# A change to a kernel

A Trainium2 kernel in Tile for eight cores. Each change is traced through the code before it is run; then its result is given, and at the end why.

## The inputs

From the reference program:

~~~python
D_MODEL = 1024
BATCH = 1
SEQ = 512
DEPTH = 2
CHUNK = 64
N_META = 16
META_PAD = CHUNK - N_META
N_A_LAYERS = DEPTH // 2
N_B_LAYERS = DEPTH - N_A_LAYERS
ROPE_THETA = 10000.0
NORM_EPS = 1e-6
NEG_INF = -1e30
RET_HEADS = 4
RET_QK_DIM = D_MODEL // RET_HEADS
RET_V_DIM = 2 * RET_QK_DIM
RET_QK_WIDTH = RET_HEADS * RET_QK_DIM
RET_VAL_WIDTH = RET_HEADS * RET_V_DIM
RET_IN_WIDTH = 2 * RET_QK_WIDTH + 2 * RET_VAL_WIDTH
SWA_HEAD_DIM = 64
SWA_Q_HEADS = D_MODEL // SWA_HEAD_DIM
SWA_KV_HEADS = 4
SWA_GROUP = SWA_Q_HEADS // SWA_KV_HEADS
SWA_WINDOW = 128
WINDOW_CHUNKS = SWA_WINDOW // CHUNK
KV_WIDTH = SWA_KV_HEADS * SWA_HEAD_DIM
N_GROUPS = 4
EXPERTS_PER_GROUP = 4
N_EXPERTS = N_GROUPS * EXPERTS_PER_GROUP
EXPERT_FF = 256
TOP_K_INNER = 2
kernel_name = "yoco_retention_swa_sink_hier_moe"
_drawn_inputs = setup_float32
def setup_float32(seed: int = 0) -> dict:
    key = jax.random.key(0)
    ks = jax.random.split(key, 24)
    f32 = jnp.float32
    def nrm(k, shape, fan_in):
        return jax.random.normal(k, shape, f32) * (fan_in ** -0.5)
    def gain(k, shape):
        return 1.0 + 0.02 * jax.random.normal(k, shape, f32)
    return {
        "x": jax.random.normal(ks[0], (BATCH, SEQ, D_MODEL), f32),
        "meta_tokens": jax.random.normal(ks[1], (N_META, D_MODEL), f32),
        "ret_norm": gain(ks[2], (N_A_LAYERS, D_MODEL)),
        "ret_w_in": nrm(ks[3], (N_A_LAYERS, D_MODEL, RET_IN_WIDTH), D_MODEL),
        "ret_w_out": nrm(ks[4], (N_A_LAYERS, RET_VAL_WIDTH, D_MODEL), RET_VAL_WIDTH),
        "kv_norm": gain(ks[5], (D_MODEL,)),
        "kv_w": nrm(ks[6], (D_MODEL, 2 * KV_WIDTH), D_MODEL),
        "kv_b": 0.02 * jax.random.normal(ks[7], (2 * KV_WIDTH,), f32),
        "swa_norm": gain(ks[8], (N_B_LAYERS, D_MODEL)),
        "swa_w_q": nrm(ks[9], (N_B_LAYERS, D_MODEL, SWA_Q_HEADS * SWA_HEAD_DIM), D_MODEL),
        "swa_b_q": 0.02 * jax.random.normal(ks[10], (N_B_LAYERS, SWA_Q_HEADS * SWA_HEAD_DIM), f32),
        "swa_sinks": 0.5 * jax.random.normal(ks[11], (N_B_LAYERS, SWA_Q_HEADS), f32),
        "swa_w_o": nrm(ks[12], (N_B_LAYERS, SWA_Q_HEADS * SWA_HEAD_DIM, D_MODEL), SWA_Q_HEADS * SWA_HEAD_DIM),
        "swa_b_o": 0.02 * jax.random.normal(ks[13], (N_B_LAYERS, D_MODEL), f32),
        "moe_norm": gain(ks[14], (DEPTH, D_MODEL)),
        "moe_w_group": nrm(ks[15], (DEPTH, D_MODEL, N_GROUPS), D_MODEL),
        "moe_w_router": nrm(ks[16], (DEPTH, D_MODEL, N_EXPERTS), D_MODEL),
        "moe_w_gate": nrm(ks[17], (DEPTH, N_EXPERTS, D_MODEL, EXPERT_FF), D_MODEL),
        "moe_w_up": nrm(ks[18], (DEPTH, N_EXPERTS, D_MODEL, EXPERT_FF), D_MODEL),
        "moe_w_down": nrm(ks[19], (DEPTH, N_EXPERTS, EXPERT_FF, D_MODEL), EXPERT_FF),
        "final_norm": gain(ks[20], (D_MODEL,)),
    }
def setup_float32(seed=0):
    import zlib
    import numpy as np
    out = dict(_drawn_inputs(seed))
    spreads = {}
    factors = {'kv_norm': 6.954,
     'swa_norm': 7.414,
     'swa_b_q': 5.684,
     'swa_sinks': 8.0,
     'final_norm': 8.7,
     'kv_b': 3.83,
     'swa_b_o': 8.0}
    for name, (base, spread) in spreads.items():
        noise = np.random.default_rng([zlib.crc32(name.encode()), seed]).standard_normal(out[name].shape)
        drawn = base * np.exp(spread * noise) if base else spread * noise
        out[name] = __import__('jax').numpy.asarray(drawn.astype(out[name].dtype))
    for name, factor in factors.items():
        out[name] = (out[name] * factor).astype(out[name].dtype)
    return out
def setup_inputs():
    return {k: jnp.asarray(v).astype(jnp.bfloat16) for k, v in setup_float32(0).items()}
~~~

## The kernel

This version passes the check below. Parts that the changes do not touch are left out, as marked.

~~~python
import contextlib
import numpy as np
import ml_dtypes
import concourse.bass as bass
from concourse import mybir
from concourse.kernels.custom_comms.operand import DstId, remote_transfer
from concourse.libnrt import (
    TRN2_NUM_CORES_PER_NODE,
    PhysicalAddress,
    get_dma_mask_from_physical,
    logical_to_physical_core_id,
)
DBG = {}
BF = mybir.dt.bfloat16
F16 = mybir.dt.float16
F32 = mybir.dt.float32
F32R = mybir.dt.float32r
AO = mybir.AluOpType
AF = mybir.ActivationFunctionType
AX = mybir.AxisListType
ALL = ("core_a", "core_b", "hbm")
GROUPS = [list(range(8))]
EPS = 1e-6
PAIR_ENGINES = 16
XO = (0, 128, 272, 400, 256)
def input_shard_spec():
    return {
        "moe_w_gate": (None, ALL, None, None),
        "moe_w_up": (None, ALL, None, None),
        "moe_w_down": (None, ALL, None, None),
    }
def _tables():
    pos = np.concatenate([16 + np.arange(512), np.arange(16)]).astype(np.float64)
    half = 128
    inv = 10000.0 ** (-np.arange(half) / half)
    ang = inv[:, None] * pos[None, :]
    cs0 = np.stack([np.cos(ang), np.sin(ang)], 1).astype(np.float32)
    cs0 = np.concatenate([cs0[:, :, 0:256], cs0[:, :, 512:528], cs0[:, :, 256:512]], 2)
    lg = np.log1p(-np.exp2(-5.0 - np.arange(4)))
    s = np.arange(128)[:, None]
    q = np.arange(512)[None, :]
    dec = np.stack([np.where(q >= s, np.exp(lg[h] * np.maximum(q - s, 0)), 0.0) for h in range(4)]) / 16.0
    sm = np.arange(16)[:, None]
    qp = pos[None, :]
    decm = np.stack([np.where(qp >= sm, np.exp(lg[h] * np.maximum(qp - sm, 0)), 0.0) for h in range(4)]) / 16.0
    inv1 = 10000.0 ** (-np.arange(32) / 32)
    inv1 = np.tile(inv1, 4)
    cs1 = []
    for c in range(8):
        p1 = np.concatenate([16 + 64 * c + np.arange(64), 2 * c + np.arange(2)])
        a1 = inv1[:, None] * p1[None, :]
        cs1.append(np.stack([np.cos(a1), np.sin(a1)], 1))
    cs1 = np.stack(cs1).astype(np.float32)
# ... lines 54 to 56 left out
def kernel(tc, ins, outs):
    nc = tc.nc
    out = outs[0]
    V, A, G, PE, SP = nc.vector, nc.scalar, nc.gpsimd, nc.tensor, nc.sync
# ... lines 61 to 72 left out
    def mm(o, l, r, st, sp, skip=False):
        PE.matmul(o, l, r, start=st, stop=sp, skip_group_check=skip)
    def coll(o, i, **kw):
        with tc.collective(replica_groups=GROUPS, shared_outs=[o], sems=1) as cc:
            (r,) = cc.sems
            inc = cc.remote_dma_broadcast_einops(o, i, remote_sem=r, **kw)
            cc.wait_inc(r, inc, acquire=[o])
    def coll2(outs_, ins_, **kw):
        with tc.collective(replica_groups=GROUPS, shared_outs=outs_, sems=len(outs_)) as cc:
            incs = [cc.remote_dma_broadcast_einops(o, i, remote_sem=r, **kw) for o, i, r in zip(outs_, ins_, cc.sems)]
            for o, r, inc in zip(outs_, cc.sems, incs):
                cc.wait_inc(r, inc, acquire=[o])
# ... lines 85 to 107 left out
    def dbg(name, ap):
        if name in DBG:
            SP.dma_start(out=DBG[name][:], in_=ap)
# ... lines 111 to 114 left out
    ):
        cur = []
        def bank(name, shape, dt=F32):
            return cur[-1].tile(shape, dt, name=name, tag="bank")
        nwarm = [0]
        def warm(n):
            nwarm[0] += 1
            ps = bank(f"warm{nwarm[0]}", [128, 512])
            for _ in range(n):
                tc.keep_in_program_order(PE.matmul(ps[:], wsrc[:, 0:128], wsrc[:], start=True, stop=True))
        def pin(ins):
            tc.keep_in_program_order(ins)
        def preload(func):
            tc.keep_in_program_order(nc.scalar.preload_act_table(func))
        wsrc = cp.tile([128, 512], BF, name="wsrc")
        V.memset(wsrc[:], 0.0)
        idb = cp.tile([128, 128], BF, name="idb")
        A.dma_start(out=idb[:], in_=t_idb[:, :])
        gr0 = cp.tile([8, 128], BF, name="gr0")
        A.dma_start(out=gr0[:], in_=ins["ret_norm"][0].rearrange("(k p) -> k p", p=128))
        idh = cp.tile([128, 128], F16, name="idh")
        graw = cp.tile([48, 128], BF, name="graw")
        gains = cp.tile([128, 7, 8], F32, name="gains")
        def gain(i, n, k0=0, k1=8):
            return gains[:, i, k0:k1].unsqueeze(2).to_broadcast([128, k1 - k0, n])
        ones_r = cp.tile([128, 128], F32R, name="ones_r")
        ones_f = cp.tile([128, 128], F32, name="ones_f")
        G.memset(ones_f[:], 1.0)
        G.tensor_scalar(out=ones_r[:], in0=ones_f[:], scalar1=1.0 / 512, scalar2=None, op0=AO.mult)
        epsc = cp.tile([128, 1], F32, name="epsc")
        G.memset(epsc[:], EPS)
        mean_b = cp.tile([128, 128], BF, name="mean_b")
        G.memset(mean_b[:], 1.0 / 1024)
        xo = cp.tile([66, 1024], BF, name="xo")
        h0T = cp.tile([128, 8, 66], F32, name="h0T", tag="hA")
        def moe_weights(i, es, after=None):
            ws = []
            for e in es:
                wg = wp.tile([128, 8, 256], BF, name=f"wg{i}{e}", tag=f"wg{e}")
                wu = wp.tile([128, 8, 256], BF, name=f"wu{i}{e}", tag=f"wu{e}")
                wd = wp.tile([128, 2, 1024], BF, name=f"wd{i}{e}", tag=f"wd{e}")
                if after is not None:
                    for w in (wg, wu, wd):
                        G.tensor_copy(w[0:1, 0, 0:1], after)
# ... lines 159 to 162 left out
            return ws
        def rsqrt(out, x):
            return A.activation(out=out, in_=x, func=AF.Abs_reciprocal_sqrt, bias=epsc[0 : x.shape[0], 0:1])
        def rms(out, x):
            return A.activation(out=out, in_=x, func=AF.Sqrt, bias=epsc[0 : x.shape[0], 0:1])
        wrs = [cp.tile([128, 8, 20], BF, name=f"wr{i}") for i in range(2)]
        wkvv = wp.tile([128, 8, 256], BF, name="wkvv")
        w1s = wp.tile([128, 4, 8, 256], BF, name="w1s", tag="w1")
        wk = wp.tile([128, 8, 256], BF, name="wk")
        wq = wp.tile([128, 8, 1024], BF, name="wq")
        def attention_operands(pool):
            kvb = cp.tile([1, 512], BF, name="kvb")
            SP.dma_start(out=kvb[:], in_=ins["kv_b"][:].unsqueeze(0))
            bq0 = pool.tile([1, 1024], BF, name="bq0")
            SP.dma_start(out=bq0[:], in_=ins["swa_b_q"][:, :])
            bk = cp.tile([1, 256], BF, name="bk")
            bq = cp.tile([1, 1024], BF, name="bq")
# ... lines 180 to 183 left out
            cs1 = cp.tile([128, 2, 66], F32, name="cs1")
            SP.dma_start(out=cs1[:], in_=t_cs1[bass.ds(pid, 1)].rearrange("a p c f -> (a p) c f"))
            mrow = cp.tile([128, 144], BF, name="mrow")
            SP.dma_start(out=mrow[:], in_=t_msk[bass.ds(pid, 1)].rearrange("a p f -> (a p) f"))
            sinkb = cp.tile([128, 8], BF, name="sinkb")
# ... lines 189 to 192 left out
        def raw_tile(name, i):
            return wp.tile([128, 2112], BF, name=name, tag=f"raw{i}")[:, 0:2048].rearrange("p (k f) -> p k f", k=8)
        class Tokens:
            def __init__(self, i, hT, n):
                self.i, self.hT, self.n = i, hT, n
                half = lambda name, h: cp.tile([128, 4, 66], F16, name=f"{name}{i}{h}", tag=f"{name}{h}")[:, :, 0:n]
                self.tT = [half("tT", h) for h in range(2)]
                self.tL = [half("tL", h) for h in range(2)]
                tt = [wp.tile([128, 2112], F16, name=f"TT{i}{h}", tag=f"raw{h}") for h in range(2)]
                w = 16 * n
                self.parts = ((0, 4), (4, 6), (6, 8))
                self.TT = [(tt[k0 // 4][:, 0 : 8 * (k1 - k0) * n] if k0 < 6 else tt[1][:, w : 2 * w]).rearrange("p (r k t) -> p r k t", r=8, k=k1 - k0) for k0, k1 in self.parts]
                self.tp = [self.tT[k0 // 4][:, k0 % 4 : k0 % 4 + k1 - k0, :] for k0, k1 in self.parts]
                self.sq = cp.tile([128, 8, 66], BF, name=f"sq{i}", tag="sq")[:, :, 0:n]
                self.st = None
            def scale(self, h):
                i, n, ks = self.i, self.n, slice(4 * h, 4 * h + 4)
                for (k0, k1), tp in zip(self.parts, self.tp):
                    if k0 // 4 == h:
                        pin(V.tensor_mul(tp, self.hT[:, k0:k1, 0:n], gain(1 + i, n, k0, k1)))
                A.activation(out=self.sq[:, ks, :], in_=self.hT[:, ks, 0:n], func=AF.Square)
            def low(self, h):
                for k in range(4):
                    kk = 4 * h + k
                    pin(V.scalar_tensor_tensor(out=self.tL[h][:, k, :], in0=self.hT[:, kk, 0 : self.n], scalar=gains[:, 1 + self.i, kk : kk + 1], in1=self.tT[h][:, k, :], op0=AO.mult, op1=AO.subtract))
            def stats(self, h):
                n = self.n
# ... lines 220 to 231 left out
        def load_raw(t, src):
            SP.dma_start(out=t, in_=src.rearrange("(k p) f -> p k f", p=128))
        def order_q(n, t):
            for h in range(2):
                V.tensor_copy(wq[:].rearrange("p k (h u n i) -> p k h u n i", h=2, u=4, n=4)[:, :, h, :, n, :], t.rearrange("p k (u h i) -> p k h u i", u=4, h=2)[:, :, h])
        with tc.sbuf_pool(name="ret", bufs=1) as rp:
            QX = rp.tile([128, 2, 4, 2, 256], F16, name="QX")
            QM = rp.tile([128, 4, 2, 16], F16, name="QM")
            VS = rp.tile([128, 2, 8], F32, name="VS")
            G.memset(VS[:], 0.0)
            vh = [rp.tile([128, 256], F16, name=f"vh{b}") for b in range(5)]
            vl = [rp.tile([128, 256], F16, name=f"vl{b}") for b in range(5)]
            sg = rp.tile([128, 2, 528], F32, name="sg")
            sdh = [rp.tile([128, 512 - 128 * b if b < 4 else 528], F16, name=f"sdh{b}") for b in range(5)]
            sdl = [rp.tile([128, 512 - 128 * b if b < 4 else 528], F16, name=f"sdl{b}") for b in range(5)]
            wo = rp.tile([128, 16, 1024], BF, name="wo")
# ... lines 248 to 255 left out
            ):
                cur.append(pj)
                win = ins["ret_w_in"][0]
                def wcols(off, k0=0, k1=8):
                    return win[128 * k0 : 128 * k1, bass.ds(off, 256)].rearrange("(k p) f -> p k f", p=128)
                xs = jp.tile([128, 4, 1024], BF, name="xs")
                xm = jp.tile([16, 1024], BF, name="xm")
                xv = ins["x"][0].rearrange("(b p) d -> p b d", p=128)
                wq_ = jp.tile([128, 8, 256], BF, name="wq_", tag="wr0")
                wk_ = jp.tile([128, 8, 256], BF, name="wk_", tag="wr1")
# ... lines 266 to 274 left out
                idf = jp.tile([128, 128], F32, name="idf")
                SP.dma_start(out=idf[:], in_=t_idf[:, :])
                csw = jp.tile([128, 2, 272], F32, name="csw")
# ... lines 278 to 282 left out
                dec = jp.tile([128, 512], F32, name="dec")
                SP.dma_start(out=dec[:], in_=t_dec[bass.ds(hd, 1)].rearrange("a p f -> (a p) f"))
                decm = jp.tile([16, 528], F32, name="decm")
# ... lines 286 to 296 left out
                XH = jp.tile([128, 8, 528], F16, name="XH")
                XL = jp.tile([128, 8, 528], F16, name="XL")
# ... lines 299 to 303 left out
                ss = jp.tile([128, 5], F32, name="ss")
                G.memset(ss[:], 1.0)
                pqk = [bank(f"pqk{j}", [128, 272]) for j in range(4)]
                for k in range(8):
                    sl = slice(128 * k, 128 * k + 128)
                    xt = xtp.tile([128, 528], BF, name=f"xt{k}", tag="xt")
                    for b in range(4):
                        PE.transpose(xt[:, XO[b] : XO[b] + 128], xs[:, b, sl], idb[:])
                    PE.transpose(xt[:, 256:272], xm[:, sl], idb[0:16, 0:16])
                    pin(A.activation(out=XH[:, k, :], in_=xt[:], func=AF.Identity, scale=gains[:, 0, k : k + 1]))
                    V.scalar_tensor_tensor(out=XL[:, k, :], in0=xt[:], scalar=gains[:, 0, k : k + 1], in1=XH[:, k, :], op0=AO.mult, op1=AO.subtract)
                    if k in (2, 4, 6, 7):
                        b = (2, 4, 6, 7).index(k)
                        pin(A.activation(out=junk[:, 0:1024], in_=xs[:, b, :], func=AF.Square, scale=1.0 / 32, accum_out=ss[:, b : b + 1]))
                pin(A.activation(out=junk[0:16, 0:1024], in_=xm[:], func=AF.Square, scale=1.0 / 32, accum_out=ss[0:16, 4:5]))
                win_ = bass.ds(hf * 256, 272)
                for k in range(8):
# ... lines 321 to 324 left out
                rtk = jp.tile([128, 5], F32, name="rtk")
                rms(rtk[:], ss[:])
                V.reciprocal(out=rtk[:], in_=rtk[:])
                rrep = jp.tile([128, 528], F32, name="rrep")
                prr = xtp.tile([128, 512], F32, name="prr", tag="xt")
                prm = xtp.tile([128, 16], F32, name="prm", tag="xt")
                for b in range(5):
                    n = 128 if b < 4 else 16
                    dg = jp.tile([128, 128], F32, name=f"dg{b}", tag=f"dg{b % 4}")
                    V.tensor_scalar(out=dg[0:n, 0:n], in0=idf[0:n, 0:n], scalar1=rtk[0:n, b : b + 1], scalar2=None, op0=AO.mult)
                    if b < 4:
                        mm(prr[:, 128 * b : 128 * b + 128], ones_f[:], dg[:], True, True)
                    else:
                        mm(prm[:], ones_f[0:16, :], dg[0:16, 0:16], True, True)
                A.copy(rrep[:, 0:256], prr[:, 0:256])
                A.copy(rrep[:, 256:272], prm[:])
                A.copy(rrep[:, 272:528], prr[:, 256:512])
                preload(AF.Silu)
                V.tensor_mul(csw[:], csw[:], rrep[:, win_].unsqueeze(1).to_broadcast([128, 2, 272]))
                x_, m_ = bass.ds(hf * 16, 256), bass.ds((1 - hf) * 256, 16)
                hx = bass.ds(hf, 1)
                for q in range(2):
                    f = jp.tile([128, 2, 272], F32, name=f"f{q}")
                    t = [jp.tile([128, 272], F32, name=f"t{q}{z}", tag="gx", bufs=2) for z in range(2)]
# ... lines 349 to 355 left out
                    for dst, src in ((lambda z: QX[:, hx, z, :, :].rearrange("p a m t -> p (a m) t"), f[:, :, x_]), (lambda z: QM[:, z, :, :], f[:, :, m_])):
                        A.copy(dst(2 * q), src)
                        V.tensor_sub(dst(2 * q + 1), src, dst(2 * q))
                pair_exchange(QX[:])
                vf = [jp.tile([128, 256], F32, name=f"vf{b}") for b in range(5)]
                for b in range(5):
                    n = 128 if b < 4 else 16
                    pv = bank(f"pv{b}", [128, 256])
                    for i, X in enumerate((XH, XL)):
                        for k in range(8):
                            mm(pv[0:n, :], X[:, k, XO[b] : XO[b] + n], wv_[:, k, :], i == 0 and k == 0, i == 1 and k == 7)
                    A.activation(out=vf[b][0:n, :], in_=pv[0:n, :], func=AF.Identity, scale=rtk[0:n, b : b + 1], accum_out=VS[0:n, hx, b : b + 1].rearrange("p a b -> p (a b)"))
                pair_exchange(VS[:])
                def after(x, *tiles):
                    for w in tiles:
                        G.tensor_copy(w[0:1, 0, 0:1], x)
# ... lines 372 to 379 left out
                def gproj(m):
                    for i, X in enumerate((XH, XL)):
                        for k in range(8):
                            for c in range(2):
                                mm(pg[m][c][:, 0 : 272 - 16 * c], wg_[:, k, m * 128 : m * 128 + 128], X[:, k, 272 * c : 272 + 256 * c], i == 0 and k == 0, i == 1 and k == 7)
                    for c in range(2):
                        w = 272 - 16 * c
                        gx = jp.tile([128, 272], F32, name=f"gx{m}{c}", tag="gx", bufs=2)
                        V.tensor_mul(gx[:, 0:w], pg[m][c][:, 0:w], rrep[:, 272 * c : 272 * c + w])
                        A.activation(out=sg[:, m, 256 * c : 256 * c + 256], in_=gx[:, 0:256], func=AF.Silu)
                        if c == 0:
                            A.activation(out=sg[:, m, 512:528], in_=gx[:, 256:272], func=AF.Silu)
                gproj(0)
                passes = [(kx, qx, m) for kx, qx in ((2, 0), (2, 1), (3, 0)) for m in range(2)]
                for b in (0, 1, 2, 3, 4):
                    n, w = (16, 512) if b == 4 else (128, 512 - 128 * b)
                    psc = bank(f"psc{b}", [128, w])
                    if b in (0, 4):
                        parts = [(slice(0, 512), lambda qx, m: QX[:, :, qx, m, :])]
                    elif b == 1:
                        parts = [(slice(0, 128), lambda qx, m: QX[:, 0, qx, m, 128:256]), (slice(128, 384), lambda qx, m: QX[:, 1, qx, m, :])]
                    else:
                        parts = [(slice(0, w), lambda qx, m, w=w: QX[:, 1, qx, m, 256 - w : 256])]
                    def keys(kx, m):
                        return QM[:, kx, m, :] if b == 4 else QX[:, b // 2, kx, m, (b % 2) * 128 : (b % 2) * 128 + 128]
                    for cols, qs in parts:
                        for j, (kx, qx, m) in enumerate(passes):
                            mm(psc[0:n, cols], keys(kx, m), qs(qx, m), j == 0, j == 5)
                    sf = jp.tile([128, 528], F32, name=f"sf{b}", tag="sf", bufs=2)
                    if b < 4:
                        V.tensor_mul(sf[:, 0:w], psc[:], dec[:, 0:w])
                    else:
                        psm = bank("psm", [16, 16])
                        for j, (kx, qx, m) in enumerate(passes):
# ... lines 414 to 416 left out
                        w = 528
                    A.copy(sdh[b][0:n, :], sf[0:n, 0:w])
                    V.tensor_sub(sdl[b][0:n, :], sf[0:n, 0:w], sdh[b][0:n, :])
                for n in range(4):
                    order_q(n, w1s[:, n])
                gproj(1)
                vm = jp.tile([128, 2, 8], F32, name="vm")
                V.tensor_add(vm[:, 0, :], VS[:, 0, :], VS[:, 1, :])
                V.tensor_scalar(out=vm[:, 0, :], in0=vm[:, 0, :], scalar1=1.0 / 512, scalar2=None, op0=AO.mult)
                V.tensor_scalar(out=vm[:, 1, :], in0=vm[:, 0, :], scalar1=-1.0, scalar2=None, op0=AO.mult)
                for b in (4, 0, 1, 2, 3):
                    n = 128 if b < 4 else 16
                    A.activation(out=vh[b][0:n, :], in_=vf[b][0:n, :], func=AF.Identity, bias=vm[0:n, 1, b : b + 1])
                    V.scalar_tensor_tensor(out=vl[b][0:n, :], in0=vf[b][0:n, :], scalar=vm[0:n, 0, b : b + 1], in1=vh[b][0:n, :], op0=AO.subtract, op1=AO.subtract)
                gp = xtp.tile([128, 48], BF, name="gp", tag="xt")
                PE.transpose(gp[:], graw[:], idb[0:48, 0:48])
# ... lines 433 to 435 left out
            with tc.sbuf_pool(name="post", bufs=1) as op:
                kvb, bk, bq, cs1, mrow, sinkb = attention_operands(op)
                y0 = op.tile([128, 8, 66], F32, name="y0")
                YS0 = op.tile([128, 8, 2, 66], F16, name="YS0")
                YS1 = op.tile([128, 8, 2, 66], F32, name="YS1")
                sqo = op.tile([128, 2, 528], F32R, name="sqo")
                pom = bank("pom", [128, 2, 16])
                for m in range(2):
# ... lines 444 to 448 left out
                    for z, (b, j) in enumerate(seq):
                        vx, sx = passes[j]
                        q0 = 0 if b == 4 else 128 * b
                        mm(po[:, q0:], vx[b][:, ms], sx[b][:, 0 : 512 - q0], z == 0, z == len(seq) - 1, skip=z not in (0, len(seq) - 1))
                    for j, (vx, sx) in enumerate(passes):
                        mm(pom[:, m, :], vx[4][:, ms], sx[4][:, 512:528], j == 0, j == 2)
                    y = y0[:] if m == 0 else YS1[:, :, 0, :]
                    V.tensor_mul(y[:, :, 0:64], po[:].rearrange("p (r t) -> p r t", t=64), sg[:, m, 0:512].rearrange("p (r t) -> p r t", t=64))
                    V.tensor_mul(y[:, :, 64:66], pom[:, m, :].rearrange("p (r t) -> p r t", t=2), sg[:, m, 512:528].rearrange("p (r t) -> p r t", t=2))
                    if m == 0:
                        A.copy(YS0[:, :, 0, :], y)
                        V.tensor_sub(YS0[:, :, 1, :], y, YS0[:, :, 0, :])
                    A.activation(out=sqo[:, m, 0:512], in_=po[:], func=AF.Square)
                    A.activation(out=sqo[:, m, 512:528], in_=pom[:, m, :], func=AF.Square)
                pss = bank("pss", [128, 512])
                pssm = bank("pssm", [128, 16])
                for m in range(2):
                    mm(pss[:], ones_r[:], sqo[:, m, 0:512], m == 0, m == 1)
                for m in range(2):
                    mm(pssm[:], ones_r[:], sqo[:, m, 512:528], m == 0, m == 1)
                A.copy(YS1[:, :, 1, 0:64], pss[:].rearrange("p (r t) -> p r t", t=64))
                V.tensor_copy(YS1[:, :, 1, 64:66], pssm[:].rearrange("p (r t) -> p r t", t=2))
                preload(AF.Sqrt)
                YR0 = op.tile([128, 8, 2, 66], F16, name="YR0")
                YR1 = op.tile([128, 8, 2, 66], F32, name="YR1")
# ... lines 474 to 481 left out
                h1T = cp.tile([128, 8, 66], F32, name="h1T", tag="hB")
                tok0 = Tokens(0, h1T, 66)
                rs = op.tile([128, 4, 66], F32, name="rs")
                yh = op.tile([128, 8, 66], F16, name="yh")
                yl = op.tile([128, 8, 66], F16, name="yl")
                phs = {(h, i): bank(f"ph{h}{i}", [128, 4, 66]) for i in range(2) for h in range(4)}
                def project(h, i, m):
                    for k in range(4):
                        for j in range(2):
                            r_ = 2 * h + j
                            w = wo[:, 2 * r_ + m, 512 * i + k * 128 : 512 * i + k * 128 + 128]
                            parts = (YR0[:, r_, 0, :], YR0[:, r_, 1, :]) if m == 0 else (yh[:, r_, :], yl[:, r_, :])
                            for z, y in enumerate(parts):
                                pin(PE.matmul(phs[h, i][:, k, :], w, y, start=(m, k, j, z) == (0, 0, 0, 0), stop=(m, j, z) == (1, 1, 1), skip_group_check=True))
# ... lines 496 to 500 left out
                for z in range(2):
                    rz, hz = slice(4 * z, 4 * z + 4), slice(2 * z, 2 * z + 2)
                    pin(A.copy(yh[:, rz, :], YR1[:, rz, 0, :]))
                    pin(G.tensor_sub(yl[:, rz, :], YR1[:, rz, 0, :], yh[:, rz, :]))
                    if z == 0:
# ... lines 506 to 508 left out
                for i in range(2):
                    c = slice(4 * i, 4 * i + 4)
                    pc = [op.tile([128, 4, 66], F32, name=f"pc{h}{i}", tag=f"pc{h}") for h in range(4)]
                    sa = op.tile([128, 4, 66], F32, name=f"sa{i}", tag="sa")
                    sb = op.tile([128, 4, 66], F32, name=f"sb{i}", tag="sb")
                    for h in range(4):
# ... lines 515 to 518 left out
                        if h == 0 or h == 1 and i == 0:
                            G.tensor_add(sa[:], pc[h][:], h0T[:, c, :] if h == 0 else sa[:])
                        if h == 2 and i == 1:
                            pin(V.tensor_add(sb[:], pc[1][:], pc[2][:]))
# ... lines 523 to 526 left out
                    pin(V.tensor_add(h1T[:, c, :], sb[:], pc[3][:]))
                    tok0.scale(i)
        dbg("h1T", h1T[:])
        def moe(i, tok, mw, hout, half_done=None, load_w1=None):
            hT, n, TT = tok.hT, tok.n, tok.TT
            nh = 2 if n * 8 > 512 else 1
            rk = 8 // nh
            with tc.sbuf_pool(name=f"moe{i}", bufs=1) as mp:
                coll2(TT, tok.tp, repeat="R p k t -> S p R k t")
                def up_banks(ix):
                    return [[bank(f"p{x}{ix}{c}", [128, rk, n]) for c in range(nh)] for x in "au"]
                def up_half(ix, banks, h):
                    e, sl = ix // 2, slice(ix % 2 * 128, ix % 2 * 128 + 128)
                    for w_, p_ in zip(mw[e][0:2], banks):
                        for k in range(4 * h, 4 * h + 4):
                            for c in range(nh):
                                p = max(j for j in range(3) if tok.parts[j][0] <= k)
                                mm(p_[c][:], w_[:, k, sl], TT[p][:, rk * c : rk * c + rk, k - tok.parts[p][0], :], k == 0, k == 7)
                tok.stats(0)
                warm(3 if i == 1 else 5)
                banks0 = up_banks(0)
                up_half(0, banks0, 0)
# ... lines 549 to 551 left out
                r = mp.tile([128, n], F32, name="r")
                rsqrt(r[:], tok.ms)
                rt = mp.tile([n, 1], F32, name="rt")
                rsqrt(rt[:], tok.mt[:, 0:1])
                preload(AF.Exp)
                RR = mp.tile([128, 8, n], F32, name="RR")
# ... lines 558 to 560 left out
                lg = mp.tile([n, 20], F32, name="lg")
                V.tensor_scalar(out=lg[:], in0=tok.lg, scalar1=rt[:, 0:1], scalar2=None, op0=AO.mult)
                sc = mp.tile([n, 16], F32, name="sc")
                V.tensor_reduce(out=sc[:, 0:1], in_=lg[:, 0:4], axis=AX.X, op=AO.max)
                V.tensor_scalar(out=sc[:, 1:2], in0=sc[:, 0:1], scalar1=-1.0, scalar2=None, op0=AO.mult)
                eg = mp.tile([n, 4], F32, name="eg")
                A.activation(out=eg[:], in_=lg[:, 0:4], func=AF.Exp, bias=sc[:, 1:2], accum_out=sc[:, 2:3])
                pen = mp.tile([n, 4], F32, name="pen")
                V.tensor_scalar(out=pen[:], in0=lg[:, 0:4], scalar1=sc[:, 0:1], scalar2=-1e30, op0=AO.is_lt, op1=AO.mult)
                el = mp.tile([n, 16], F32, name="el")
                V.tensor_add(el[:].rearrange("p (g e) -> p g e", e=4), lg[:, 4:20].rearrange("p (g e) -> p g e", e=4), pen[:].unsqueeze(2).to_broadcast([n, 4, 4]))
                t8 = mp.tile([n, 8], F32, name="t8")
                V.max(out=t8[:], in_=el[:])
                V.tensor_sub(sc[:, 4:5], t8[:, 1:2], t8[:, 0:1])
                A.activation(out=sc[:, 5:6], in_=sc[:, 4:5], func=AF.Exp)
                preload(AF.Silu)
                V.tensor_scalar(out=sc[:, 6:7], in0=sc[:, 5:6], scalar1=1.0, scalar2=sc[:, 2:3], op0=AO.add, op1=AO.mult)
                V.reciprocal(out=sc[:, 7:8], in_=sc[:, 6:7])
                V.tensor_mul(sc[:, 7:8], sc[:, 7:8], rt[:])
                V.tensor_mul(sc[:, 8:9], sc[:, 7:8], sc[:, 5:6])
                g1 = mp.tile([n, 16], F32, name="g1")
                g2 = mp.tile([n, 16], F32, name="g2")
                V.tensor_scalar(out=g1[:], in0=el[:], scalar1=t8[:, 0:1], scalar2=sc[:, 7:8], op0=AO.is_equal, op1=AO.mult)
                V.tensor_scalar(out=g2[:], in0=el[:], scalar1=t8[:, 1:2], scalar2=sc[:, 8:9], op0=AO.is_equal, op1=AO.mult)
                gt = mp.tile([n, 16], F16, name="gt")
                V.tensor_add(gt[:], g1[:], g2[:])
                hid = mp.tile([128, 4, 8, n], F16, name="hid")
                def keep(ix, ins):
                    if ix > 1:
                        pin(ins)
                GS = mp.tile([128, 16, n], F16, name="GS")
                GR = mp.tile([128, 8, 2, n], F16, name="GR")
                def replicate_gates():
                    for c0, c1 in ((0, 7), (7, 14), (14, 16)):
                        pgr = bank(f"pgr{c0}", [128, c1 - c0, n])
                        for e in range(c0, c1):
                            mm(pgr[:, e - c0, :], gt[:, e : e + 1].to_broadcast([n, 128]), idh[0:n, 0:n], True, True)
                        A.copy(GS[:, c0:c1, :], pgr[:])
                    coll(GR[:], GS[:].rearrange("p (s e) t -> p s e t", e=2), rearrange="R p S e t -> S p R e t")
                    if i == 0:
                        load_w1(GR)
                def up(ix):
                    e = ix // 2
                    if ix == 0:
                        pa, pu = banks0
                        up_half(0, banks0, 1)
                    else:
                        pa, pu = banks = up_banks(ix)
                        up_half(ix, banks, 0)
# ... lines 610 to 612 left out
                    for c in range(nh):
                        cr = slice(rk * c, rk * c + rk)
                        s_ = mp.tile([128, rk, n], F16, name=f"s{ix}{c}", tag="s_", bufs=2)
                        keep(ix, V.tensor_mul(s_[:], pa[c][:], RR[:, cr, :]))
                        s2 = mp.tile([128, rk, n], F16, name=f"s2{ix}{c}", tag="s2", bufs=2)
                        A.activation(out=s2[:], in_=s_[:], func=AF.Silu)
                        if ix > 1:
                            V.tensor_mul(s2[:], s2[:], GR[:, cr, e, :])
                        keep(ix, V.tensor_mul(hid[:, ix, cr, :], s2[:], pu[c][:]))
                def gates(ix):
                    for c in range(nh):
                        cr = slice(rk * c, rk * c + rk)
                        pin(V.tensor_mul(hid[:, ix, cr, :], hid[:, ix, cr, :], GR[:, cr, ix // 2, :]))
# ... lines 626 to 632 left out
                P0 = [mp.tile([128, 8, 4, n], F16, name=f"P0{h}") for h in range(2)]
                PR = [mp.tile([128, 8, 4, n], F16, name=f"PR{h}") for h in range(2)]
                groups = ((0, 1, 2), (3,), (4,), (5,), (6,), (7,)) if nh == 2 else ((0, 1, 2, 3), (4,), (5,), (6,), (7,))
                for ks in groups:
                    py = {(k, c): bank(f"py{k}{c}", [128, rk, n]) for k in ks for c in range(nh)}
# ... lines 638 to 642 left out
                    for k in ks:
                        for c in range(nh):
                            dst = P0[k // 4][:, rk * c : rk * c + rk, k % 4, :]
                            if (k + c) % 2:
                                V.tensor_copy(dst, py[k, c][:])
                            else:
                                A.copy(dst, py[k, c][:])
                    if ks[-1] % 4 == 3:
                        h = ks[-1] // 4
                        coll(PR[h][:], P0[h][:], rearrange="R p S k t -> S p R k t")
                for h in range(2):
                    pr = bank(f"pr{h}", [128, 4, n])
                    for r_ in range(8):
                        mm(pr[:], idh[:], PR[h][:, r_, :, :], r_ == 0, r_ == 7)
                    if i == 1 and h == 0:
                        warm(4)
                    V.tensor_add(hout[:, 4 * h : 4 * h + 4, :], pr[:], hT[:, 4 * h : 4 * h + 4, :])
                    if half_done is not None:
                        half_done(h)
        with tc.sbuf_pool(name="att", bufs=1) as ap:
            h2T = cp.tile([128, 8, 66], F32, name="h2T", tag="hA")
            hk = ap.tile([128, 8, 66], F16, name="hk")
            hq = ap.tile([128, 8, 64], F16, name="hq")
            pkv = bank("pkv", [128, 4, 66])
            sqa = ap.tile([128, 8, 66], BF, name="sqa")
            pms = bank("pms", [128, 66])
            pqs = [bank(f"pqa{z}", [128, 4, 64]) for z in range(2)]
            def kv_part(h):
                for k in range(4 * h, 4 * h + 4):
                    for j in range(4):
                        sl = slice(j * 128, j * 128 + 128)
                        mm(pkv[:, j, :], wk[:, k, sl] if j < 2 else wkvv[:, k, j * 128 - 256 : j * 128 - 128], hk[:, k, :], k == 0 and j == 0, False, skip=True)
            def q_part(z, h):
                for y, j in enumerate((2 * z, 2 * z + 1, 4 + 2 * z, 5 + 2 * z)):
                    for k in range(4 * h, 4 * h + 4):
                        pin(PE.matmul(pqs[z][:, y, :], wq[:, k, j * 128 : j * 128 + 128], hq[:, k, :], start=k == 0 and y == 0, stop=False, skip_group_check=True))
            def half_done(h):
                sl = slice(4 * h, 4 * h + 4)
                A.activation(out=sqa[:, sl, :], in_=h2T[:, sl, :], func=AF.Square)
                V.tensor_mul(hk[:, sl, :], h2T[:, sl, :], gain(3, 66, 4 * h, 4 * h + 4))
                V.tensor_mul(hq[:, sl, :], h2T[:, sl, 0:64], gain(4, 64, 4 * h, 4 * h + 4))
                if h == 1:
                    q_part(0, 0)
                    q_part(1, 0)
                for k in range(4 * h, 4 * h + 4):
                    mm(pms[:], mean_b[:], sqa[:, k, :], k == 0, k == 7)
                kv_part(h)
            w1 = wp.tile([128, 8, 1024], BF, name="w1", tag="w1")
            wov = ins["swa_w_o"][0].rearrange("(nn b u d) m -> b d nn u m", nn=2, b=2, u=4)
            def load_w1(GR):
                for b in range(2):
                    for nn in range(2):
                        piece = w1[64 * b : 64 * b + 64, 4 * nn : 4 * nn + 4, :]
                        G.tensor_copy(piece[0:1, 0, 0:1], GR[64 * b : 64 * b + 1, 0, 0, 0:1])
                        SP.dma_start(out=piece, in_=wov[b, :, nn])
            moe(0, tok0, mw0, h2T, half_done=half_done, load_w1=load_w1)
            dbg("h2T", h2T[:])
            r2 = ap.tile([128, 66], F32, name="r2")
            rsqrt(r2[:], pms[:])
            preload(AF.Exp)
            rmh = ap.tile([1, 66], F16, name="rmh")
            V.scalar_tensor_tensor(out=rmh[:], in0=pms[0:1, :], scalar=EPS, in1=r2[0:1, :], op0=AO.add, op1=AO.mult)
            csr1 = ap.tile([128, 2, 66], F32, name="csr1")
            V.tensor_mul(csr1[:], cs1[:], r2[:].unsqueeze(1).to_broadcast([128, 2, 66]))
            hb = ap.tile([128, 8, 64], F32, name="hb")
            G.tensor_add(hb[:], h2T[:, :, 0:64], gain(6, 64))
            for j in range(4):
                sl = slice(j * 128, j * 128 + 128)
                mm(pkv[:, j, :], bk[0:1, sl] if j < 2 else kvb[0:1, sl], rmh[0:1, 0:66], False, True, skip=True)
            KV = ap.tile([128, 4, 66], F16, name="KV")
            def rope(dst, ps, n_u, n_t, scale, tag):
                c_ = csr1[:, 0, 0:n_t].unsqueeze(1).to_broadcast([128, n_u, n_t])
                s_ = csr1[:, 1, 0:n_t].unsqueeze(1).to_broadcast([128, n_u, n_t])
                t = [ap.tile([128, n_u, n_t], F32, name=f"rt{tag}{z}") for z in range(4)]
                a_, b_ = ps[:, 0:n_u, :], ps[:, n_u : 2 * n_u, :]
                for z, (src, tab) in enumerate(((a_, c_), (b_, s_), (b_, c_), (a_, s_))):
                    V.scalar_tensor_tensor(out=t[z][:], in0=src, scalar=scale, in1=tab, op0=AO.mult, op1=AO.mult)
                V.tensor_sub(dst[:, 0], t[0][:], t[1][:])
                V.tensor_add(dst[:, 1], t[2][:], t[3][:])
            V.tensor_mul(KV[:, 2:4, :], pkv[:, 2:4, :], r2[:].unsqueeze(1).to_broadcast([128, 2, 66]))
            rope(KV[:, 0:2, :].unsqueeze(2), pkv, 1, 66, 1.0, "k")
            KVA = ap.tile([128, 8, 4, 66], F16, name="KVA")
            coll(KVA[:], KV[:], repeat="R p a t -> S p R a t")
            mw1 = moe_weights(1, (0, 1), KVA[0:1, 0, 0, 0:1])
            prev = (pid + 7) % 8
            bnd = ap.tile([128, 4, 144], F16, name="bnd")
            V.tensor_copy(bnd[:, :, 64:128], KV[:, :, 0:64])
            V.tensor_copy(bnd[:, :, 0:64], KVA[:, bass.ds(prev, 1), :, 0:64].rearrange("p r a t -> p (r a) t"))
            V.tensor_copy(bnd[:, :, 128:144].rearrange("p a (r t) -> p a r t", t=2), KVA[:, :, :, 64:66].rearrange("p r a t -> p a r t"))
            Q = ap.tile([128, 8, 64], F16, name="Q")
            for z in range(2):
                pq = pqs[z]
                q_part(z, 1)
                for y, j in enumerate((2 * z, 2 * z + 1, 4 + 2 * z, 5 + 2 * z)):
                    mm(pq[:, y, :], bq[0:1, j * 128 : j * 128 + 128], rmh[0:1, 0:64], False, True, skip=True)
                rope(Q[:].rearrange("p (a u) t -> p a u t", a=2)[:, :, 2 * z : 2 * z + 2, :], pq, 2, 64, 0.125, f"q{z}")
            warm(7)
            vtm = ap.tile([128, 2, 256], F16, name="vtm")
            pin(G.memset(vtm[:, 1, :], 0.0))
            pvt = bank("pvt", [128, 2, 256], F16)
            for j in range(2):
                PE.transpose(pvt[:, 0, j * 128 : j * 128 + 128], bnd[:, 2 + j, 0:128], idh[:])
                PE.transpose(pvt[0:16, 1, j * 128 : j * 128 + 128], bnd[:, 2 + j, 128:144], idh[:])
            mx = ap.tile([128, 8], F32, name="mx")
            nmx = ap.tile([128, 8], F32, name="nmx")
            es = ap.tile([128, 8], F32, name="es")
            Pm = ap.tile([128, 8, 144], F16, name="Pm")
            sm = ap.tile([128, 8], F32, name="sm")
            A.copy(vtm[:, 0, :], pvt[:, 0, :])
            A.copy(vtm[0:16, 1, :], pvt[0:16, 1, :])
            pT = bank("pT", [128, 8, 128], F16)
            pTm = bank("pTm", [16, 8, 128], F16)
            PT = ap.tile([128, 8, 128], F16, name="PT")
            PTm = ap.tile([128, 8, 128], F16, name="PTm")
            pin(G.memset(PTm[:], 0.0))
            pS = []
            for n in range(4):
                ps = bank(f"psS{n}", [128, 2, 144])
                p32 = slice(32 * n, 32 * n + 32)
                for up_ in range(2):
                    for ab in range(2):
                        mm(ps[:, up_, :], Q[p32, ab * 4 + 2 * up_ : ab * 4 + 2 * up_ + 2, :], bnd[p32, ab, :], ab == 0, False)
                    mm(ps[:, up_, :], mean_b[p32, :], mrow[p32, :], False, True)
                pS.append(ps)
            warm(8)
            for z in range(2):
                g4 = slice(4 * z, 4 * z + 4)
                for n in (2 * z, 2 * z + 1):
                    V.tensor_reduce(out=mx[:, 2 * n : 2 * n + 2], in_=pS[n][:], axis=AX.X, op=AO.max)
                V.tensor_tensor(out=mx[:, g4], in0=mx[:, g4], in1=sinkb[:, g4], op=AO.max)
                V.tensor_scalar(out=nmx[:, g4], in0=mx[:, g4], scalar1=-1.0, scalar2=None, op0=AO.mult)
                V.tensor_tensor(out=es[:, g4], in0=sinkb[:, g4], in1=mx[:, g4], op=AO.subtract)
            for z in range(2):
                g4 = slice(4 * z, 4 * z + 4)
                for g in range(4 * z, 4 * z + 4):
                    A.activation(out=Pm[:, g, :], in_=pS[g // 2][:, g % 2, :], func=AF.Exp, bias=nmx[:, g : g + 1], accum_out=sm[:, g : g + 1])
                    if g % 4 == 0:
                        A.activation(out=es[:, g4], in_=es[:, g4], func=AF.Exp)
                for n in (2 * z, 2 * z + 1):
                    g2 = slice(2 * n, 2 * n + 2)
                    V.tensor_add(sm[:, g2], sm[:, g2], es[:, g2])
                    V.reciprocal(out=sm[:, g2], in_=sm[:, g2])
                    for g in (2 * n, 2 * n + 1):
                        V.tensor_scalar(out=Pm[:, g, :], in0=Pm[:, g, :], scalar1=sm[:, g : g + 1], scalar2=None, op0=AO.mult)
                        PE.transpose(pT[:, g, :], Pm[:, g, 0:128], idh[:])
                        PE.transpose(pTm[:, g, :], Pm[:, g, 128:144], idh[:])
            preload(AF.Abs_reciprocal_sqrt)
            for z in range(2):
                g4 = slice(4 * z, 4 * z + 4)
                A.copy(PT[:, g4, :], pT[:, g4, :])
                V.tensor_copy(PTm[0:16, g4, :], pTm[:, g4, :])
            po = [bank(f"poA{b}", [128, 512]) for b in range(2)]
            oT = ap.tile([128, 8, 64], F16, name="oT")
            for n in range(4):
                b, nn = n % 2, n // 2
                o = po[b][64 * b : 64 * b + 64, nn * 256 : nn * 256 + 256]
                mm(o, vtm[:, 0, n * 64 : n * 64 + 64], PT[:, 2 * n : 2 * n + 2, :].rearrange("p a c -> p (a c)"), True, False)
                mm(o, vtm[:, 1, n * 64 : n * 64 + 64], PTm[:, 2 * n : 2 * n + 2, :].rearrange("p a c -> p (a c)"), False, True)
            A.copy(oT[0:64, :, :], po[0][0:64, :].rearrange("p (a c) -> p a c", c=64))
            V.tensor_copy(oT[64:128, :, :], po[1][64:128, :].rearrange("p (a c) -> p a c", c=64))
            h3T = cp.tile([128, 8, 66], F32, name="h3T", tag="hB")[:, :, 0:64]
            tok1 = Tokens(1, h3T, 64)
            for h in range(2):
                pw = bank(f"pw{h}", [128, 4, 64])
                for k in range(4):
                    for t in range(8):
                        mm(pw[:, k, :], w1[:, t, 512 * h + k * 128 : 512 * h + k * 128 + 128], oT[:, t, :], t == 0, t == 7)
                V.tensor_add(h3T[:, 4 * h : 4 * h + 4, :], pw[:], hb[:, 4 * h : 4 * h + 4, :])
                tok1.scale(h)
            h4T = cp.tile([128, 8, 66], F32, name="h4T", tag="hA")[:, :, 0:64]
            fp = ap
            fo = [fp.tile([64, 512], BF, name=f"fo{h}") for h in range(2)]
            FA = [fp.tile([64, 8, 512], BF, name=f"FA{h}") for h in range(2)]
            fg = fp.tile([128, 8, 64], F16, name="fg")
            sqf = fp.tile([128, 8, 64], BF, name="sqf")
            rt = fp.tile([64, 1], F32, name="frt")
            fb = []
            def final_half(h):
                if h == 0:
                    fb.extend([bank("fpst", [64, 2]), bank("pf", [64, 8, 128], F16)])
                pst, pf = fb
                ks = slice(4 * h, 4 * h + 4)
                A.activation(out=sqf[:, ks, :], in_=h4T[:, ks, :], func=AF.Square)
                V.tensor_mul(fg[:, ks, :], h4T[:, ks, :], gain(5, 64, 4 * h, 4 * h + 4))
                for k in range(4 * h, 4 * h + 4):
                    mm(pst[:], sqf[:, k, :], mean_b[:, 0:2], k == 0, k == 7)
                for k in range(4 * h, 4 * h + 4):
                    PE.transpose(pf[:, k, :], fg[:, k, :], idh[:])
            moe(1, tok1, mw1, h4T, half_done=final_half)
            pst, pf = fb
            rsqrt(rt[:], pst[:, 0:1])
            pfh = [pf[:, 4 * h : 4 * h + 4, :].rearrange("t k p -> t (k p)") for h in range(2)]
            V.tensor_scalar(out=fo[0][:], in0=pfh[0], scalar1=rt[:, 0:1], scalar2=None, op0=AO.mult)
            A.activation(out=fo[1][:], in_=pfh[1], func=AF.Identity, scale=rt[:, 0:1])
            coll2([t[:] for t in FA], [t[:] for t in fo], repeat="R t d -> S t R d")
            for h in range(2):
                SP.dma_start(out=out[0].rearrange("(r t) d -> t r d", t=64)[:, :, 512 * h : 512 * h + 512], in_=FA[h][:])
~~~

## The check

Each version is built for the chip and then run in the instruction-level simulator with its race detector on. The run must end, and the outputs must be finite and agree with the reference within bounds. A version can fail by a data race, a semaphore race, a deadlock, NaN or inf, wrong values, a read of memory that it has not written, or a refusal by the build. The simulator fills memory that was never written with NaN and refuses most reads of bytes that still belong to an earlier tile. Tile gives a tile its slot at its first write; tiles of one tag take their slots in the order in which the code first writes them, while other ready work may be reordered; a deadlock over slots is found when the kernel is built. The race detector takes semaphore waits and drains, with what follows from them, as order. Queue order serves between TensorE's matmuls and transposes, except in the row-tile case below; on another engine it does not order a compute instruction's write after an earlier compute instruction's read, whatever the distance. It also counts as data races, when nothing orders them, two engines on one PSUM bank and 32-partition quadrant, reads included; two matmuls from different row tiles of one tiling mode into one bank and quadrant; and two Pool instructions in which different Q7 cores both read or both write the same 16 partitions, the cores being counted from each operand's start partition. A wait on an engine's compute instruction covers its earlier compute instructions. Most reads of SBUF or PSUM bytes last written under another tensor's name are refused, padding included.

## Change 1, to the kernel above

~~~diff
--- before.py
+++ after.py
@@ -811,11 +811,12 @@
                 tok1.scale(h)
             h4T = cp.tile([128, 8, 66], F32, name="h4T", tag="hA")[:, :, 0:64]
             fp = ap
-            fo = [fp.tile([64, 512], BF, name=f"fo{h}") for h in range(2)]
-            FA = [fp.tile([64, 8, 512], BF, name=f"FA{h}") for h in range(2)]
+            fo = [fp.tile([64, 512], F16, name="fo0"), fp.tile([64, 257], F32, name="fo1")]
+            FA = [fp.tile([64, 8, 512], F16, name="FA0"), fp.tile([64, 8, 257], F32, name="FA1")]
+            FN = fp.tile([64, 8, 512], BF, name="FN")
+            rt = fo[1][:, 256:257]
             fg = fp.tile([128, 8, 64], F16, name="fg")
             sqf = fp.tile([128, 8, 64], BF, name="sqf")
-            rt = fp.tile([64, 1], F32, name="frt")
             fb = []
             def final_half(h):
                 if h == 0:
@@ -828,12 +829,20 @@
                     mm(pst[:], sqf[:, k, :], mean_b[:, 0:2], k == 0, k == 7)
                 for k in range(4 * h, 4 * h + 4):
                     PE.transpose(pf[:, k, :], fg[:, k, :], idh[:])
+                if h == 0:
+                    A.copy(fo[0][:], pf[:, 0:4, :].rearrange("t k p -> t (k p)"))
             moe(1, tok1, mw1, h4T, half_done=final_half)
             pst, pf = fb
-            rsqrt(rt[:], pst[:, 0:1])
-            pfh = [pf[:, 4 * h : 4 * h + 4, :].rearrange("t k p -> t (k p)") for h in range(2)]
-            V.tensor_scalar(out=fo[0][:], in0=pfh[0], scalar1=rt[:, 0:1], scalar2=None, op0=AO.mult)
-            A.activation(out=fo[1][:], in_=pfh[1], func=AF.Identity, scale=rt[:, 0:1])
+            rsqrt(rt, pst[:, 0:1])
+            V.tensor_scalar(out=fo[1][:, 0:256].bitcast(BF), in0=pf[:, 4:8, :].rearrange("t k p -> t (k p)"), scalar1=rt, scalar2=None, op0=AO.mult)
             coll2([t[:] for t in FA], [t[:] for t in fo], repeat="R t d -> S t R d")
-            for h in range(2):
-                SP.dma_start(out=out[0].rearrange("(r t) d -> t r d", t=64)[:, :, 512 * h : 512 * h + 512], in_=FA[h][:])
+            ov = out[0].rearrange("(r t) d -> t r d", t=64)
+            SP.dma_start(out=ov[:, :, 512:1024], in_=FA[1][:, :, 0:256].bitcast(BF))
+            ra = FA[1][:, :, 256:257]
+            for z in range(2):
+                for r_ in range(4 * z, 4 * z + 4):
+                    if r_ % 4 == 3:
+                        A.activation(out=FN[:, r_, :], in_=FA[0][:, r_, :], func=AF.Identity, scale=ra[:, r_, :])
+                    else:
+                        V.tensor_scalar(out=FN[:, r_, :], in0=FA[0][:, r_, :], scalar1=ra[:, r_, :], scalar2=None, op0=AO.mult)
+            SP.dma_start(out=ov[:, :, 0:512], in_=FN[:])
~~~

### Trace

1. The hunks, in order.
- Hunk 1, tiles: `fo` becomes `fo0` [64,512] F16 and `fo1` [64,257] F32. `FA` becomes `FA0` [64,8,512] F16 and `FA1` [64,8,257] F32. `FN` [64,8,512] BF is new. `rt` is now column 256 of `fo1`, and the tile `frt` is gone.
- Hunk 2, in `final_half`: at h = 0, ScalarE copies `pf[:, 0:4, :]` into `fo[0]`.
- Hunk 2, after `moe(1, ...)`: `rsqrt` writes `rt` inside `fo[1]`. VectorE writes the bf16 view of `fo[1][:, 0:256]`. Both go out by `coll2`.
- Hunk 2, tail: a DMA of the bf16 view of `FA[1]` to columns 512:1024, eight scaling operations from `FA[0]` to `FN`, and a DMA of `FN` to columns 0:512. PSUM bank requests and the two collective semaphores keep their number.

2. Shapes of the mixed tile. `fo[1]` has 257 words, or 1028 bytes, per partition. `fo[1][:, 0:256].bitcast(BF)` covers bytes 0 to 1023 as 512 bf16 elements, and column 256 is bytes 1024 to 1027. Do the two writes overlap? They do not. The VectorE instruction reads `rt` as its scalar and writes other bytes, but its scalar comes from ScalarE's `rsqrt`, a true dependency on the same tile. That cross-engine read after write gets a semaphore from the dependency tracking.

3. Is every byte of `fo[1]` written before it is sent? Bytes 0 to 1023 come from `V.tensor_scalar` and 1024 to 1027 from `rsqrt(rt, pst[:, 0:1])`, both on 64 partitions. The send reads `t[:]`, all 257 words. There is no unwritten tail, and the name is the same tensor throughout, since the view only changes the dtype. Could a pair of bf16 values look like a NaN when taken as F32? The word's exponent is that of its upper bf16 half, which is finite when the output is finite, so the word is finite too.

4. The early copy. At h = 0 the code transposes k = 0..3 into `pf[:, k, :]`, then runs `A.copy(fo[0][:], pf[:, 0:4, :]...)`. `pf` is [64,8,128] F16, or 2048 bytes, exactly one bank. At h = 1, PE transposes k = 4..7 into the same bank and the same two quadrants. Would the ScalarE read and those PE writes be unordered? They touch disjoint columns, but the tile dependencies work by bank within one tensor, so the pair is serialised: the transpose for k = 4 waits for the copy. The later VectorE read of columns 4:8 waits for the transpose of k = 7, which itself came after the copy, so ScalarE and VectorE do not meet on that bank unordered.

5. Do the h = 1 transposes damage data or sums? The Trainium skill's PSUM page says a transpose with a 2-byte output overwrites and clears the bank's written-bits, never the data. `pf` holds no accumulation. The running sum `pst` is in a different tile and so a different bank, accumulating from k = 0 in half 0 to k = 7 in half 1. Nothing new writes there. Each transposed run of 64 partitions by 128 elements has even length and an aligned start: k = 4 starts at byte 1024.

6. Bank slots. `fpst` and `pf` are still requested at h = 0 and first written by the matmuls and transposes there. The bank for `pr1` is written after them. The extra reader of `pf` depends only on the first four transposes and on `fo0`, a tile with its own slot and no earlier holder in its tag. Could the copy wait on something later than itself? Its inputs are all ahead of it, so no cycle forms.

7. Operand legality.
- `A.copy`: F16 PSUM read, F16 SBUF write.
- `V.tensor_scalar`: F16 PSUM input at byte 1024 of its bank, a [64,1] F32 scalar, bf16 SBUF output.
- `rsqrt`: its helper slices `epsc[0 : x.shape[0], 0:1]` with x of 64 partitions.
- The tail: F16 SBUF input, bf16 SBUF output, scalar or scale `ra[:, r_, :]`, which from a [64,8,1] view is [64,1] at a 4-byte aligned address.
All start at partition 0, so no two inputs start in different quadrants. No GpSimd instruction touches PSUM.

8. The collective. `repeat="R t d -> S t R d"` takes d = 512 for the first pair and d = 257 for the second. Each destination's row for sender R has the source's dtype and size, 1024 and 1028 bytes, so no cast is requested. Does 257, a prime, matter? A contiguous run of 1028 bytes is far under the 64 KiB row that the DMA page names, and the 64 partitions share out over 16 engines. `coll2` makes one semaphore per output and waits on each with its own increment, as many as before.

9. Order of the tail reads. All reads of `FA[0]` and `FA[1]` follow `cc.wait_inc(r, inc, acquire=[o])`, where o covers each whole tile. The first DMA reads `FA[1][:, :, 0:256].bitcast(BF)`: partition step 2056 words becomes 4112 elements, R step 257 becomes 514, 512 elements inside. It reads bytes 0 to 1023 of each slot. The scalar reads touch bytes 1024 to 1027. Reads against reads in SBUF make no race here.

10. The scaling loop. z = 0: r_ = 0, 1, 2 on VectorE, 3 on ScalarE. z = 1: r_ = 4, 5, 6 on VectorE, 7 on ScalarE. All eight `FN[:, r_, :]` are written, each once, 512 elements on 64 partitions. The final DMA reads `FN[:]` and depends on both engines' writes. Output columns 0:512 and 512:1024 are disjoint in DRAM.

11. Values. Which rt meets which token? `FA[1][t, R, 256]` is sender R's factor for its token t, and `FA[0][t, R, :]` is that sender's row t. The product goes to row R·64 + t, as `(r t)` lays out. Before, the product of the F16 PSUM value and the F32 factor was rounded once to bf16. Now the F16 value passes unchanged through `fo[0]` and `FA[0]`, then is multiplied by the same F32 factor and rounded once. There is no new rounding and no new overflow, since `fg` was F16 already. The second half is unchanged apart from moving from ScalarE to VectorE.

12. Activation tables. Square, Copy and Identity run beside the final Abs_reciprocal_sqrt. The skill's ScalarE page says the load before each activation that needs one is inserted by the compiler, and copy and identity are in every set.

13. Space. The growth is `FN` 8192, `FA1` 32 and `fo1` 4 bytes per partition, less `frt`, about 8 KiB. Live in this phase: `wp` about 73 KiB, `cp` roughly 20 KiB, `ap` with the new tiles roughly 52 KiB, `moe1` near 30 KiB. The sum is about 175 KiB against about 208 KiB. Left-out lines hide a few small tiles, yet the gap is much larger than 5 KiB, and the large `ret` pool is closed by then.

14. Removed code. `frt` had only the two old scaling readers, both rewritten. `pfh` is gone, with no reader left. No wait written by hand goes with them.

15. Weighing. No fault was found. The riskiest new access is ScalarE's read of `pf` between two groups of PE transposes in the same bank, closed by the bank-wise ordering within `pf`. Next is the dtype view over a 257-word row, closed by the full coverage in steps 2 and 3. The forecast is a pass, with the remaining doubt on how the builder treats the view and the odd-sized broadcast.

Verdict before the run: it passes the check (chance of passing: 83 in 100).

### Result

The version passed the check.

## Why change 1 passed

A near version produced NaN or inf:

~~~text
concourse.bass_interp.WorkerFailure: Worker process crashed during simulation: 1 (exit code 1), 4 (exit code 1), 8 (exit code 1)
Worker 1 raised bass_rust.NonfiniteError: fo1_2299 has 1 nan elements, 0.0030398832684824903%
(The other workers' errors are in this exception's `raised`, and on stderr.)
~~~

From that version to this one:

~~~diff
--- before.py
+++ after.py
@@ -812,8 +812,8 @@
             h4T = cp.tile([128, 8, 66], F32, name="h4T", tag="hA")[:, :, 0:64]
             fp = ap
-            fo = [fp.tile([64, 512], F16, name="fo0"), fp.tile([64, 514], BF, name="fo1")]
-            FA = [fp.tile([64, 8, 512], F16, name="FA0"), fp.tile([64, 8, 514], BF, name="FA1")]
+            fo = [fp.tile([64, 512], F16, name="fo0"), fp.tile([64, 257], F32, name="fo1")]
+            FA = [fp.tile([64, 8, 512], F16, name="FA0"), fp.tile([64, 8, 257], F32, name="FA1")]
             FN = fp.tile([64, 8, 512], BF, name="FN")
-            rt = fo[1][:, 512:514].bitcast(F32)
+            rt = fo[1][:, 256:257]
             fg = fp.tile([128, 8, 64], F16, name="fg")
             sqf = fp.tile([128, 8, 64], BF, name="sqf")
@@ -835,9 +835,9 @@
             pst, pf = fb
             rsqrt(rt, pst[:, 0:1])
-            V.tensor_scalar(out=fo[1][:, 0:512], in0=pf[:, 4:8, :].rearrange("t k p -> t (k p)"), scalar1=rt, scalar2=None, op0=AO.mult)
+            V.tensor_scalar(out=fo[1][:, 0:256].bitcast(BF), in0=pf[:, 4:8, :].rearrange("t k p -> t (k p)"), scalar1=rt, scalar2=None, op0=AO.mult)
             coll2([t[:] for t in FA], [t[:] for t in fo], repeat="R t d -> S t R d")
             ov = out[0].rearrange("(r t) d -> t r d", t=64)
-            SP.dma_start(out=ov[:, :, 512:1024], in_=FA[1][:, :, 0:512])
-            ra = FA[1][:, :, 512:514].bitcast(F32)
+            SP.dma_start(out=ov[:, :, 512:1024], in_=FA[1][:, :, 0:256].bitcast(BF))
+            ra = FA[1][:, :, 256:257]
             for z in range(2):
                 for r_ in range(4 * z, 4 * z + 4):
~~~

The easiest place to break was the tile that carries two kinds of data: bf16 results and the F32 factor `rt`. The near version declared it `fp.tile([64, 514], BF, name="fo1")` and wrote the factor through `fo[1][:, 512:514].bitcast(F32)`. The message names `fo1` with 1 nan element, 0.00304 %, which is 1 of 64 × 514 = 32896 bf16 elements. So the simulator judged the bytes in the dtype of the view that read them: the send reads `t[:]`, which takes no bitcast and so is bf16. The message does not name the element. The passing version shows where it lies: it computes the same values, its bf16 results are finite in the output, and the word of each factor is finite as F32. What remains is the low half of one factor: those 16 bits are mantissa bits of a finite F32, and by chance read as a bf16 NaN.

Here `fo1` is `fp.tile([64, 257], F32, name="fo1")`. `rt = fo[1][:, 256:257]` is read as what it is. `fo[1][:, 0:256].bitcast(BF)` packs two bf16 values into each word; the upper one supplies sign and exponent, the lower only mantissa bits, so finite results give finite words. The tail reads `FA1` as bf16 in the columns of results and as F32 in the column of factors, so the arrived bytes pass the same test. That the test goes by the dtype of the view that is read comes from the simulator's source; the bit layout is that of the formats.

The early `A.copy(fo[0][:], ...)` from `pf` shares a bank with the later transposes, and Tile orders them by bank.

On a chip. No chip run of this version is shown, and a pass in the simulator leaves that open.

The trace in hindsight. Step 3 decided it: it asked whether two bf16 values could look like an F32 NaN and closed that by the exponent of the upper half. It did not note that the reverse view, an F32 seen as two bf16, is the unsafe one; the near run shows that. Step 15 ranked the `pf` read above this view.

Step 8 is false in "waits on each with its own increment": `cc.wait_inc` executes nothing here, and later accesses of the buffers in `acquire=` wait for the count. The tail reads `FA[0]` and `FA[1]`, so the order in step 9 holds.

The pass settles step 15's doubt on the view and the 257-wide broadcast. Step 13 is an estimate with left-out tiles; the build found the space.

To carry over. When a change packs an F32 value and bf16 values into one tile, check the dtype of each view through which the tile is read, which is the declared one where no bitcast is taken: paired finite bf16 values form finite F32 words, but the low half of an F32 can read as a bf16 NaN.
